# A change to a kernel

A Trainium2 kernel in raw Bass. Each change is traced through the code before it is run; then its result is given, and at the end why.

## The inputs

From the reference program:

~~~python
D_MODEL = 2048
BATCH = 1
SEQ = 256
DEPTH = 1
HYENA_WIDTH = 1024
HYENA_ORDER = 2
HYENA_EMB = 33
HYENA_FILTER_HIDDEN = 64
HYENA_FAST_DECAY = 0.3
HYENA_SLOW_DECAY = 1.5
HYENA_TARGET = 1e-2
MLSTM_WIDTH = 1024
MLSTM_HEADS = 4
MLSTM_HEAD_DIM = MLSTM_WIDTH // MLSTM_HEADS
MLSTM_CHUNK = 128
N_MLSTM_GATES = 4 * MLSTM_HEADS
SHORT_CONV = 3
SHORT_CONV_CH = 3 * HYENA_WIDTH + 2 * MLSTM_WIDTH
IN_COLS = SHORT_CONV_CH + 2 * MLSTM_WIDTH + N_MLSTM_GATES + 2 * D_MODEL
FFN_HIDDEN = -(-8 * D_MODEL // (3 * 256)) * 256
RMS_EPS = 1e-6
GLA_HEADS = 4
GLA_DK = D_MODEL // 16
GLA_DV = D_MODEL // 8
GLA_GATE_RANK = 16
GLA_GATE_TAU = 16.0
GLA_CHUNK = 64
CONV_WIDTH = 4
NSA_HEADS = 8
NSA_KV_HEADS = 2
NSA_GROUP = NSA_HEADS // NSA_KV_HEADS
NSA_HEAD_DIM = 128
CMP_BLOCK = 32
CMP_STRIDE = 16
CMP_HIDDEN = 128
SEL_BLOCK = 64
SEL_TOPK = 16
WINDOW = 512
Q_BLOCK = 128
D_FF = -(-8 * D_MODEL // (3 * 256)) * 256
EPS = 1e-6
NEG = -1e30
GLA_QK = GLA_HEADS * GLA_DK
def setup_inputs(seed=0):
    out = dict(first_inputs(seed))
    for name, value in second_inputs(seed + 1).items():
        if name != "x":
            out[name + "_2"] = value
    return out
def setup_inputs(seed=0):
    import zlib
    import numpy as np
    out = dict(_drawn_inputs(seed))
    spreads = {}
    factors = {'filt_freq1': 2.897,
     'attn_norm_g_2': 4.616,
     'gla_gate_w2_2': 3.555,
     'gla_gate_b_2': 171.818,
     'gla_norm_g_2': 6.566,
     'nsa_q_norm_g_2': 8.0,
     'nsa_kc_norm_g_2': 200.0,
     'nsa_ks_norm_g_2': 25.232,
     'nsa_kw_norm_g_2': 23.407,
     'cmp_k_pos_2': 8.0,
     'cmp_v_pos_2': 21.688,
     'ffn_norm_g_2': 13.413}
    for name, (base, spread) in spreads.items():
        noise = np.random.default_rng([zlib.crc32(name.encode()), seed]).standard_normal(out[name].shape)
        drawn = base * np.exp(spread * noise) if base else spread * noise
        out[name] = jnp.asarray(drawn.astype(out[name].dtype))
    for name, factor in factors.items():
        out[name] = (out[name] * factor).astype(out[name].dtype)
    return out
~~~

## The kernel

This version passes the check below. Parts that the changes do not touch are left out, as marked.

~~~python
from contextlib import ExitStack
import math
import numpy as np
import concourse.bass as bass
from concourse import mybir
F32 = mybir.dt.float32
F32R = mybir.dt.float32r
I32 = mybir.dt.int32
U8 = mybir.dt.uint8
U16 = mybir.dt.uint16
ALU = mybir.AluOpType
ACT = mybir.ActivationFunctionType
AX = mybir.AxisListType
T = 256
KB = 1024
NEG = -1.0e30
EPS = 1e-6
RU = 16
SU = 8
# ... lines 20 to 30 stand in the diff
    n = 0
    for name, k in (("norm1", 16), ("norm2", 16), ("normf", 16), ("attn", 16), ("ffn", 16),
                    ("cw0", 40), ("cw1", 40), ("cw2", 40), ("cb", 40), ("hb", 16),
                    ("gw0", 16), ("gw1", 16), ("gw2", 16), ("gw3", 16), ("gb", 4), ("gng", 2),
# ... lines 35 to 40 left out
class Signal:
    def __init__(self, sem):
        self.sem, self.n, self.at, self.counted = sem, 0, {}, None
    def restart(self):
        self.n, self.at, self.counted = 0, {}, self.at
    def mark(self, *steps):
        self.n += 1
        for s in steps:
            s = s if isinstance(s, tuple) else (s,)
            assert s not in self.at, s
            self.at[s] = self.n
        return self.sem, 1
    def done(self, *step):
        if self.counted is None:
            return self.sem, 1
        return self.sem, self.counted[step]
    def has(self, *step):
        return self.counted is not None and step in self.counted
# ... lines 59 to 79 left out
    def tiles(self, n):
        for k in range(n):
            yield k
            self.i += 1
            self.passed.update(self.marks.get(self.i, ()))
            self.due += self.rate
            while self.due >= 1.0:
                self.due -= 1.0
                next(self.side, None)
# ... lines 89 to 92 left out
def build(nc, A, out):
    with ExitStack() as ctx:
        def sem(name):
            return ctx.enter_context(nc.semaphore(name))
        wt, m, hy, ml, gl, ns = stages = [
            Stage(sem, n) for n in ("weights", "main", "hyena", "mlstm", "gla", "nsa")]
# ... lines 99 to 105 stand in the diff
        def at(name, shape, dt, off):
            return nc.alloc_sbuf_tensor_at(name, shape, dt, offset=off)
        def bump(name, shape, dt=F32):
            t = at(name, shape, dt, cur[0])
# ... lines 110 to 112 left out
        WH = bump("WH", [128, NSPL, SU * 128], F32R)
        WL = bump("WL", [128, NSPL, SU * 128], F32R)
        hn_off = cur[0]
        HNH = bump("HNH", [128, 16, T], F32R)
        HNL = bump("HNL", [128, 16, T], F32R)
        HNP = at("HNP", [128, 4, 8, T], U16, hn_off)
# ... lines 119 to 131 left out
        cur[0] = xt_off = (cur[0] + 511) // 512 * 512
        XT = bump("XT", [128, 16, T])
        X = at("X", [128, 2, 2048], F32, xt_off)
        arena = cur[0]
        limit = nc.sbuf_usable_end
        def ar(name, shape, kb, dt=F32):
# ... lines 138 to 143 stand in the diff
        def sb(turn):
            return PB[3 + turn % 5]
# ... lines 146 to 150 left out
        def f32(ap):
            return ap.bitcast(F32)
# ... lines 153 to 169 left out
        def flat(x):
            return x.rearrange("p a n -> p (a n)")
# ... lines 172 to 226 left out
        MXP = at("MXP", [128, 4, 8, T], U16, arena + 8 * KB)
        MXF = ar("MXF", [128, 16, T], 44)
# ... lines 229 to 240 stand in the diff
        ZP = at("ZP", [128, 2, 2, 512], U16, arena + 88 * KB)
        ZTP = at("ZTP", [128, 8, T], U16, arena + 40 * KB)
# ... lines 243 to 308 left out
        both_halves = order.index(("w_in2", 4))
        summed, wider = {}, set()
        for stage, name in ((1, "w_gu"), (3, "w_gu2")):
            for j in range(1, 11):
# ... lines 313 to 319 stand in the diff
            slots = NSPL + MORE if n in wider else NSPL
            if n in summed:
                splits += [((*summed[n], i), 16 * n + t, slots) for t, i in STARTS.items()]
            elif n - 1 not in summed and name != "w_cmp":
                splits += [((2 * n + half,), 16 * n + 8 * half, slots) for half in range(2)]
        slot, slot_before, first_in_slot, due, tile = {}, {}, {}, {}, 0
        held = [(-1, None)] * (NSPL + MORE)
        for s, (key, first, slots) in enumerate(splits):
            place = min(range(slots), key=lambda p: held[p][0])
            slot[key], slot_before[key] = place, held[place][1]
            if place >= NSPL and held[place][0] < s - 50:
                first_in_slot[key] = 1 if first < 16 * order.index(("w_gu2", 0)) else 3
            held[place] = s, key
            if s > 10:
                tile = max(tile, splits[s - slots + 1][1], first - 24 if slots == NSPL else 0)
# ... lines 335 to 344 left out
            return RAW[:, raw_place[n], :] if raw_place[n] < NRAW else RAWX[:, :]
# ... lines 346 to 354 stand in the diff
        half = SU * 128
        def source(key):
            if len(key) == 1:
                n, k = divmod(key[0], 2)
                return raw_at(n)[:, k * half:(k + 1) * half]
            gate, up = (raw_at(n) for n in pair_of(*key[:3]))
            x, k = {"b11": (gate, 0), "b21": (gate, 1), "b22": (up, 1), "t1": (up, 0), "t2": (up, 1), "t3": (gate, 0),
                    "t4": (gate, 1)}[BLOCKS[key[3]]]
            return x[:, k * half:(k + 1) * half]
        def low_of(key):
            raw, hi = source(key), wh(key)
            if key[0] // 2 != both_halves or len(key) > 1:
                return wl(key), raw, f32(hi)
            raw, hi = (x.rearrange("p (t s c) -> p t s c", s=2, c=64)[:, :, 1, :] for x in (raw, hi))
# ... lines 369 to 371 left out
        def low_half(*key):
            return (wt.pool if by_pool(key) else wt.dve).done("wl", *key)
        NT = {}
# ... lines 375 to 432 left out
        def sync(e):
            w = Walk()
            def raw(n):
# ... lines 436 to 441 left out
                elif p in summed:
# ... lines 443 to 449 stand in the diff
                    e.wait_ge(*low_half(2 * p))
                    e.wait_ge(*low_half(2 * p + 1))
                e.dma_start(raw_at(n), A[name][i]).then_inc(raw_landed[raw_place[n]], 16)
            def tiles(n):
                for k in w.tiles(n):
                    for n in raw_due.get(w.i, ()):
                        raw(n)
                    yield k
            def run(n):
                for _ in tiles(n):
                    pass
            def filter_loads(q):
# ... lines 462 to 464 left out
                e.dma_start(WIN[:, :, :, :], A["win"][qt]).then_inc(landed["win"], 16)
                if q:
                    e.wait_ge(*hy.dve.done("w3l", q - 1))
                e.dma_start(W3[:, :, :], A["filt_w3"][:, o, :, qt * 256:(qt + 1) * 256]).then_inc(landed["w3"], 16)
            def values_turned(blk):
# ... lines 470 to 472 left out
                e.dma_start(VPT[:, :, :, :, :].rearrange("p s k c n -> p (s k c) n"),
                            VP[:, :, :, :, :].rearrange("p s k c n -> p (s k c n)"),
                            transpose=True).then_inc(landed["values"], 16)
# ... lines 476 to 492 left out
            def mlstm():
                e.wait_ge(*hy.dve.done("end"))
                e.dma_start(MSK[:, :, :, :], A["mmask"]).then_inc(landed["mmask"], 16)
                e.dma_start(SEL[:, :, :], A["sel4"]).then_inc(landed["sel4"], 16)
                yield from idle(49)
            def first_half(n):
                e.dma_start(RAW[:, n, 0:half], A["w_in_a"][n][:, 0:half]).then_inc(landed[f"first{2 * n}"], 16)
# ... lines 500 to 533 left out
            def projected_turned(g):
                for h in range(2):
                    e.wait_ge(*m.act.done("pr planes", g, h))
                    e.dma_start(PRT[:, :, h * 128:h * 128 + 128], PRP[:, h, :, :].rearrange("p s n -> p (s n)"),
                                transpose=True).then_inc(landed["projected"], 16)
# ... lines 539 to 548 left out
            for g in range(4):
                e.dma_start(X[:, :, columns(g)], A["x"][:, :, columns(g)]).then_inc(landed[f"xx{g}"], 16)
            def turned_by_dma(dst, planes, *name):
                if by_dma.index(name):
                    e.wait_ge(*turn_before(*name))
                for h in range(2):
                    e.wait_ge(*m.act.done("planes", *name, h))
                    e.dma_start(dst[:, :, h * 128:h * 128 + 128], planes[:, h, :, :].rearrange("p s n -> p (s n)"),
                                transpose=True).then_inc(landed["planes"], 16)
# ... lines 558 to 569 stand in the diff
                for k in tiles(96):
                    if g and k == 4:
# ... lines 572 to 581 left out
            for g in range(4):
                if g >= 2:
# ... lines 584 to 589 stand in the diff
                    if g == 0 and k == 60:
                        e.wait_ge(*turn_landed("z", 1, 10))
                        gains(0)
                        gains(1)
                    if g and k == 36:
                        if g == 1:
                            e.wait_ge(*wt.pe.done("nt", NT["gu1"] + 43))
                        turned_by_dma(HNP[:, g - 1, :, :], TMP, "hn", 2, g - 1)
            e.wait_ge(*wt.pe.done("nt", NT["dn1"] + 7))
            e.dma_start(LM4[:, :, :], A["lmask"]).then_inc(landed["lmask"], 16)
            e.dma_start(RST[:, :], A["reset"]).then_inc(landed["reset"], 16)
            e.dma_start(GW2[:, :], A["gla_gate_w2"]).then_inc(landed["gw2"], 16)
            e.dma_start(AM[:, :], A["amask"]).then_inc(landed["amask"], 16)
            e.dma_start(POS[:, :, :], A["posT"]).then_inc(landed["pos"], 16)
            e.dma_start(CW2[:, :, :], A["cmp_w2"]).then_inc(landed["cw2"], 16)
            e.dma_start(SUM4[:, :], A["sum4"]).then_inc(landed["sum4"], 16)
            e.dma_start(CM[:, :, :, :], A["cmask"]).then_inc(landed["cmask"], 16)
            run(9 * 16)
            w.marks = second_marks(w.i)
            w.beside(second(w, other_levels(), other_outputs(), other_compression(), other_heads(w)), 1.3)
            for name, j, first, of in SECOND:
                run(of)
# ... lines 612 to 616 left out
                            e.wait_ge(*wt.pe.done("nt", NT["nq1"] + 1))
                        turned_by_dma(HNP[:, g - 1, :, :], XP, "hn", 3, g - 1)
# ... lines 619 to 624 stand in the diff
                for h in range(2):
                    e.wait_ge(*m.dve.done("x", "dn2", g, h))
                    e.dma_start(out[:, h, columns(g)], X[:, h, columns(g)]).then_inc(stored, 16)
            e.wait_ge(stored, 128)
        def tensor(e):
# ... lines 630 to 643 left out
            def ntile(o, hi, lo, ks, steps, ready=None, hooks={}):
                for n in w.tiles(len(ks)):
# ... lines 646 to 649 left out
                    last, end = n == len(ks) - 1, r == SU - 1
                    if ready:
                        ready(k)
                    if r == 0:
                        e.wait_ge(*low_half(u))
                    e.matmul(o, wh((u,))[:, c], hi[:, k, :], start=n == 0, stop=False)
                    t = e.matmul(o, wh((u,))[:, c], lo[:, k, :], start=False, stop=last)
                    if last or end:
                        t.then_inc(*wt.pe.mark(*(steps if last else ()), *([("unit", u)] if end else ())))
            def tile_row(nt, n=16, ready=None, hooks={}):
                main_free(nt)
                ntile(mb(nt)[:, 0:T], HNH, HNL, range(n), [("nt", nt)], ready, hooks)
# ... lines 662 to 664 left out
            def first_group(banks):
                ready = hn_ready(0)
                for n in w.tiles(64):
# ... lines 668 to 671 left out
                    for r in range(2):
# ... lines 673 to 676 left out
                        for h in range(2):
                            o, x = banks[h][:, 0:512], slice(h * 128, (h + 1) * 128)
                            if h == 0 and (r == 0 or u < 2):
                                e.wait_ge(*wt.act.done("wh", u, *([r] if u < 2 else [])))
# ... lines 681 to 688 left out
            def group(nt, hi, lo, K, ready=None, hooks={}, banks=None, part=None, in_turn=False):
                first, count = part or (0, 4 * K)
                for n in w.tiles(count):
# ... lines 692 to 695 left out
                    h, pair = divmod(q // 4, 2) if p == K // 4 - 1 or p == 0 and not in_turn else (q // 4 % 2, q // 8)
# ... lines 697 to 702 left out
                    for r in range(2):
# ... lines 704 to 706 left out
                        if h == 0 and r == 0:
                            e.wait_ge(*wt.act.done("wh", u))
                        e.matmul(o, hi[:, k, x], WH[:, s, c], start=k == 0, stop=False)
                        e.matmul(o, lo[:, k, x], WH[:, s, c], start=False, stop=False)
                        if h == 0 and r == 0:
                            e.wait_ge(*low_half(u))
                        t = e.matmul(o, hi[:, k, x], WL[:, s, c], start=False, stop=k == K - 1)
                    steps = ([("nt", nt + h)] if k == K - 1 else []) + ([("unit", u)] if h else [])
                    if steps:
                        t.then_inc(*wt.pe.mark(*steps))
            def summed_group(stage, j, gu):
                nt = NT[gu] + 4
                banks = {2: mb(nt), 3: mb(nt + 1), 4: mb(nt + 2), 1: PB[3], 5: PB[4], 6: PB[5], 7: PB[6], 8: PB[7]}
                def bank_free(q):
                    if j > 1:
                        e.wait_ge(*(m.act if q == 1 else m.dve).done("taken", stage, j - 1, q))
                    elif q in (2, 3, 4):
                        main_free(nt + q - 2)
                    else:
# ... lines 726 to 758 stand in the diff
                        if n % 4:
# ... lines 760 to 772 stand in the diff
                            t = e.matmul(banks[q][:, :], HNH[:, k, x], wl((u,))[:, c], start=False, stop=k == 15)
                        steps = ([("product", stage, j, q)] if k == 15 else []) + ([("unit", u)] if h else [])
                        if j == 10 and q == 8 and k == 15:
                            steps.append(("nt", nt + 39))
# ... lines 777 to 783 stand in the diff
                    for h in range(2):
# ... lines 785 to 791 left out
            def turn_x(stage, step, g):
                turn(("hn", stage), X, g, lambda h: e.wait_ge(*m.dve.done(*step, g, h)))
# ... lines 794 to 845 left out
            def hyena():
# ... lines 847 to 855 left out
                for blk in range(8):
# ... lines 857 to 870 left out
                    banks = [wide_bank("bu", blk, 0), wide_bank("bu", blk, 1)]
# ... lines 872 to 1025 left out
            def values(h):
# ... lines 1027 to 1188 left out
            for name, j, first, of in SECOND:
# ... lines 1190 to 1199 left out
                elif name == "cmp":
# ... lines 1201 to 1204 left out
                    for l in w.tiles(of):
                        l += first
                        p, r = divmod(w.i, RU)
                        if r == 0:
                            e.wait_ge(*raw_is_there(p))
# ... lines 1210 to 1230 left out
            ffn(3, "mn", "gu2", "dn2")
        def scalar(e):
            w = Walk()
            def high(*key):
                if key in ((2,), (4,)):
# ... lines 1236 to 1249 stand in the diff
                    for key in due.get(w.i, ()):
                        high(*key)
                    yield k
            def run(n):
                for _ in tiles(n):
                    pass
            def normed(stage, k, gain, x, scale=True):
                e.activation(HNH[:, k, :], x, ACT.Copy, scale=vec(gain, k)).then_inc(*m.act.mark(("hn", stage, k)))
            def filter_high(q):
                e.wait_ge(landed["w3"], 16 * (q + 1))
# ... lines 1260 to 1267 left out
            def values_split(blk):
                j = 2 * (blk % 4)
                if blk:
                    e.wait_ge(landed["values"], 16 * blk)
# ... lines 1272 to 1542 left out
            def projected(g, hs=range(2)):
# ... lines 1544 to 1579 left out
            def short_conv(g, k):
                at = {0: 17, 1: 9}.get(g, 6)
                if k in (at, at + 3):
                    projected_split(g, (k - at) // 3)
                at = {4: 39, 9: 39}.get(g, 42)
# ... lines 1585 to 1724 left out
            def ffn(stage, before, gain, gu, dn):
# ... lines 1726 to 1731 left out
                    joined(ZF[:, k:k + 2, :], ZTP, q, "z", stage, j)
# ... lines 1733 to 1740 stand in the diff
                        *m.act.mark(("hd", stage, j, 0), ("hd", stage, j, 1)))
                def sums_rounded():
                    e.wait_ge(*m.dve.done("sums made", stage))
                    e.activation(flat4(SAH[:, :, :, :]), flat4(SAF[:, :, :, :]), ACT.Copy).then_inc(
                        *m.act.mark(("sums", stage)))
                for k in tiles(64):
                    if k == 4 and stage == 1:
                        x_normed(stage, gain, 2)
                    if k == 18:
                        normed_turned(stage, gain, 3)
# ... lines 1751 to 1771 stand in the diff
                            hidden_joined(j - 1, (k - 74) // 8)
# ... lines 1773 to 1801 left out
            def evicted(name, nt, g=0, last=None):
                for h in range(2):
                    e.wait_ge(*wt.pe.done("nt", nt + h))
                    if last:
                        e.wait_ge(*m.pe.done(*last, 1))
# ... lines 1807 to 1948 left out
            ffn(3, "mn", "ffn", "gu2", "dn2")
        def vector(e):
            w = Walk()
            def low(*key):
                if by_pool(key):
                    return
                to, raw, hi = low_of(key)
                e.wait_ge(*wt.act.done("wh", *key))
# ... lines 1957 to 1970 stand in the diff
                    e.wait_ge(*wt.dve.done("sum", *s, 4))
                    e.tensor_tensor(b11, b22, b11, ALU.subtract).then_inc(*wt.dve.mark(("sum", *s, i)))
                if BLOCKS[i] == "t4":
                    e.wait_ge(*low_half(*s, 1))
                    e.wait_ge(*wt.dve.done("sum", *s, 4))
                    e.tensor_tensor(b21, b22, b21, ALU.add).then_inc(*wt.dve.mark(("sum", *s, i)))
            def tiles(n):
# ... lines 1978 to 1985 stand in the diff
                    pass
            def normed(stage, k, gain, x):
                e.wait_ge(*m.act.done("hn", stage, k))
                e.scalar_tensor_tensor(out=HNL[:, k, :], in0=x, scalar=vec(gain, k), in1=f32(HNH[:, k, :]),
# ... lines 1990 to 1994 left out
            def conv_outer(g, q):
# ... lines 1996 to 2001 left out
                for i, j in enumerate(js):
                    y = b[:, 256 * i:256 * i + 256]
                    e.scalar_tensor_tensor(out=y[:, 1:T], in0=TAP[:, 2 * q + i, 0:T - 1], scalar=vec("cw0", j),
                                           in1=y[:, 1:T], op0=ALU.mult, op1=ALU.add).then_inc(*m.dve.mark(("ct", j)))
                for i, j in enumerate(js):
                    y = b[:, 256 * i:256 * i + 256]
                    e.wait_ge(*m.dve.done("ct", j))
                    e.scalar_tensor_tensor(out=conv_to(j)[:, 0:T - 1], in0=TAP[:, 2 * q + i, 1:T], scalar=vec("cw2", j),
                                           in1=y[:, 0:T - 1], op0=ALU.mult, op1=ALU.add).then_inc(*m.dve.mark())
                    e.tensor_copy(conv_to(j)[:, T - 1:T], y[:, T - 1:T]).then_inc(
                        *m.dve.mark(("conv", j), *([frees("pr", g, q)] if i else [])))
            def filters(q):
                for c in range(2):
                    e.wait_ge(*hy.pe.done("fw", q, c))
                    if c == 0:
                        e.wait_ge(landed["win"], 16 * (q + 1))
# ... lines 2018 to 2146 left out
            def mlstm():
# ... lines 2148 to 2162 left out
                for i in range(2):
                    back = slice(None, None, -1) if i else slice(None)
# ... lines 2165 to 2171 left out
                for i in range(2):
                    back = slice(None, None, -1) if i else slice(None)
# ... lines 2174 to 2224 left out
                for h in range(4):
# ... lines 2226 to 2231 left out
                    for i in range(2):
                        for c in range(2):
                            last = i == 1 and c == 1
# ... lines 2235 to 2285 left out
            def levels():
# ... lines 2287 to 2294 left out
                def before(lv):
# ... lines 2296 to 2390 left out
            def values(h):
                e.wait_ge(*ns.act.done("mn", h))
                e.tensor_tensor(MNL[:, h, :], bank("values", h)[:, 0:T], f32(MNH[:, h, :]), ALU.subtract).then_inc(
                    *ns.dve.mark(("mn", h), frees("values", h)))
# ... lines 2395 to 2540 left out
            for g in range(1, 10):
                for k in tiles(64):
                    if g == 1 and k == 6:
                        token_rstd(0)
                    at = {1: 64, 5: 45}.get(g, 48)
# ... lines 2546 to 2609 left out
            def residual(name, g, hs=range(2)):
                for h in hs:
                    nt = NT[name] + 2 * g + h
                    e.wait_ge(*wt.pe.done("nt", nt))
                    e.tensor_tensor(X[:, h, columns(g)], mb(nt)[:, 0:512], X[:, h, columns(g)], ALU.add).then_inc(
# ... lines 2615 to 2627 left out
            for g in range(4):
# ... lines 2629 to 2634 left out
                for h in range(2):
# ... lines 2636 to 2641 left out
                    e.tensor_tensor(MIX[:, h, columns(g)], SIG[:, h, :], MIX[:, h, columns(g)], ALU.add).then_inc(
# ... lines 2643 to 2655 left out
            def ffn(stage, before, gain, gu, dn):
# ... lines 2657 to 2660 left out
                                    ALU.subtract).then_inc(*m.dve.mark(("hd", stage, j, 0), ("hd", stage, j, 1)))
                def row_sums():
# ... lines 2663 to 2674 stand in the diff
                    e.wait_ge(*m.dve.prev())
                    e.tensor_tensor(s3, s1, a11, ALU.subtract).then_inc(*m.dve.mark())
                    e.wait_ge(*m.dve.prev())
                    e.tensor_tensor(s0, s3, a12, ALU.add).then_inc(*m.dve.mark(("sums made", stage)))
                def row_sums_low():
                    e.wait_ge(*m.act.done("sums", stage))
# ... lines 2681 to 2703 stand in the diff
                def gate_summed(j, h):
                    nt, q = NT[gu] + 4, (2, 4)[h]
                    e.wait_ge(*wt.pe.done("product", stage, j, q))
                    e.wait_ge(*m.dve.done("taken", stage, j, 5))
                    e.tensor_tensor(SIG[:, h, :], SIG[:, h, :], mb(nt + q - 2)[:, 0:512], ALU.add).then_inc(
                        *m.dve.mark(("taken", stage, j, q), *([("free", nt + (39, 0, 38)[q - 2])] if j == 10 else [])))
                def up_summed(j):
                    nt = NT[gu] + 4
                    for h in range(2):
                        q = (3, 8)[h]
                        e.wait_ge(*wt.pe.done("product", stage, j, q))
                        e.tensor_tensor(UPS[:, h, :], UPS[:, h, :], (PB[7] if h else mb(nt + 1))[:, 0:512], ALU.add).then_inc(
# ... lines 2716 to 2722 left out
                for k in tiles(64):
# ... lines 2724 to 2731 left out
                        normed_turned(stage, gain, 3)
                    if k == 44:
# ... lines 2734 to 2742 stand in the diff
                    e.wait_ge(*m.act.done("silu", stage, 0, h))
                    e.scalar_tensor_tensor(out=SIG[:, h, :], in0=mb(nt)[:, 0:512], scalar=RTOK[:, h:h + 1],
                                           in1=SIG[:, h, :], op0=ALU.mult, op1=ALU.mult).then_inc(
                                               *m.dve.mark(("z", stage, 0, h), ("free", nt)))
                for j in range(1, 11):
                    for k in tiles(128):
                        products_summed(j, k)
                        if k in (114, 116):
                            gate_summed(j, (k - 114) // 2)
                        if j == 10 and k in (105, 113):
# ... lines 2753 to 2758 stand in the diff
                        if g == 0 and k == 96:
                            remainder(10)
                        if g and stage == 1 and k in (70, 74):
# ... lines 2762 to 2767 stand in the diff
                        for h in range(2):
                            e.wait_ge(*m.act.done("sq", 2, 0, g, h))
                            e.tensor_tensor(X[:, h, columns(g)], X[:, h, columns(g)], GNF[:, g % 2, :],
                                            ALU.mult).then_inc(*m.dve.mark(("xn", g, h)))
            ffn(1, "wo", "norm2", "gu1", "dn1")
            def conv_earlier(name, g, q):
                b, js = bank(name, g, q), [4 * g + 2 * q + i + (8 if name == "vg" else 0) for i in range(2)]
                e.wait_ge(*m.act.done("c4", js[1]))
                for tap in range(1, 4):
                    for i, j in enumerate(js):
# ... lines 2778 to 2780 left out
                        e.scalar_tensor_tensor(out=y[:, tap:T], in0=b[:, 256 * i:256 * i + T - tap],
                                               scalar=vec(f"gw{3 - tap}", j), in1=y[:, tap:T], op0=ALU.mult,
                                               op1=ALU.add).then_inc(*m.dve.mark(
                                                   ("c", j) if tap == 3 else ("tap", j, tap),
                                                   *([frees(name, g, q)] if tap == 3 and i else [])))
            e.wait_ge(landed["lmask"], 16)
            e.tensor_copy(LM[:, :, :], LM4[:, :, :]).then_inc(*m.dve.mark("lm"))
            for k in tiles(64):
# ... lines 2789 to 2795 left out
                if k == 44:
                    e.wait_ge(*m.act.done("sq", 2, 1, 3, 1))
                    e.tensor_reduce(MS[:, :, :], SSQ[:, :, :, :], AX.X, ALU.add).then_inc(*m.dve.mark(("ms", 2)))
# ... lines 2799 to 2838 left out
            def blocks(x):
# ... lines 2840 to 2844 left out
                for g in range(2):
                    win = bank("kc", 0, x)[:, 256 * g:256 * g + 256].rearrange("p (n l) -> p l n", l=16)
                    for half in range(2):
                        ls = slice(half * 16, (half + 1) * 16)
                        last = g == 1 and half == 1
# ... lines 2850 to 2917 left out
        def gpsimd(e):
            w = Walk()
            def low(*key):
                if not by_pool(key):
                    return
                to, raw, hi = low_of(key)
                e.wait_ge(*wt.act.done("wh", *key))
                e.tensor_tensor(to, raw, hi, ALU.subtract).then_inc(*wt.pool.mark(("wl", *key)))
            def tiles(n):
                for k in w.tiles(n):
                    if w.i == 49:
                        low(9)
                    for key in due.get(w.i - 1, ()):
                        low(*key)
                    yield k
            def run(n):
                for _ in tiles(n):
                    pass
# ... lines 2936 to 3027 left out
            run(16 * 8)
            run(22 * 64)
            run(16 * 44)
# ... lines 3031 to 3033 left out
        for stage in stages:
# ... lines 3035 to 3037 left out
        block.scalar(scalar)
# ... lines 3039 to 3044 stand in the diff
        for d in range(4):
            yield 8 * j + d
            yield 8 * j + 4 + d
def tiles(w, kt=None):
    K, N = w.shape
    t = w.reshape(K // 128, 128, N // 128, 128).transpose(2, 0, 1, 3)
    return t.reshape(-1, 128, 128)
def units(t):
    return np.ascontiguousarray(t.reshape(-1, RU, 128, 128).transpose(0, 2, 1, 3)).reshape(-1, 128, RU * 128)
def groups(*ws):
    parts = []
    for w in ws:
        K, N = w.shape
# ... lines 3058 to 3063 left out
def consts():
# ... lines 3065 to 3069 left out
    C, S = np.cos(ang), np.sin(ang)
# ... lines 3071 to 3081 left out
    win = np.exp((-tl * np.abs(d)[None, :]).astype(f)).astype(np.float32)
# ... lines 3083 to 3119 left out
    c["sum4"] = np.tile(np.eye(32, dtype=np.float32), (4, 1))
# ... lines 3121 to 3206 left out
~~~

## The check

Each version is built for the chip and then run in the instruction-level simulator with its race detector on. The run must end, and the outputs must be finite and agree with the reference within bounds. A version can fail by a data race, a semaphore race, a deadlock, NaN or inf, wrong values, a read of memory that it has not written, or a refusal by the build. The simulator fills memory that was never written with NaN and refuses most reads of bytes that still belong to an earlier tile.

## Change 1, to the kernel above

~~~diff
--- before.py
+++ after.py
@@ -20,11 +20,9 @@
 NRAW = 3
 NSPL = 4
 MORE = 3
-BLOCKS = ("b11", "b21", "b22", "t1", "t2", "t3", "t4")
-BANK_OF = (1, 2, 3, 5, 6, 7, 4)
-SUMMED = (1,)
-FIRST_PLAIN = 0
-SUM_BEHIND = {0: 3, 2: 4, 3: 5, 4: 6}
+BLOCKS = ("b11", "b21", "t1", "b22", "t2", "t3", "t4")
+BANK_OF = (1, 2, 5, 3, 6, 7, 4)
+SUM_BEHIND = {0: (2,), 3: (4, 5), 4: (6,)}
 STARTS = {(32 * i + 6) // 7: i for i in range(7)}
 VECS = {}
 def vec_layout():
@@ -99,7 +97,7 @@
         raw_landed = [sem(f"raw_landed{i}") for i in range(NRAW + 1)]
         landed = {n: sem(f"{n}_landed") for n in (
             "vec", "x0", "x1", "x2", "x3", "x4", "x5", "x6", "x7", "x8", "raw0", "raw1", "first2", "first4", "norm1", "xtok0", "xtok1", "wg", "xx0", "xx1", "xx2", "xx3", "gain0", "gain1", "ident", "df", "dg", "zt", "fw1", "fw2",
-            "win", "w3", "mmask", "sel4", "lmask", "reset", "gw2", "planes", "projected", "values", "amask", "pos", "cw2", "cmask", "sum4")}
+            "win", "w3", "mmask", "sel4", "lmask", "reset", "gw2", "planes", "projected", "values", "amask", "pos", "cw2", "cmask", "sum4", "x away", "x back")}
         stored = sem("stored")
         base = (nc.sbuf_base + 511) // 512 * 512
         cur = [base]
@@ -138,6 +136,7 @@
             off = arena + int(kb * KB)
             assert off + int(np.prod(shape[1:])) * 4 <= limit, name
             return at(name, shape, dt, off)
+        AWAY = nc.dram_tensor("away", (128, 2, 2048), F32).ap()
         PB = [nc.alloc_psum_tensor(f"PB{i}", [128, 512], F32) for i in range(8)]
         def mb(nt):
             return PB[nt % 3]
@@ -229,12 +228,11 @@
         XP = at("XP", [128, 2, 2, 512], U16, arena + 60 * KB)
         HDH = ar("HDH", [128, 44, T], 0, F32R)
         HDL = ar("HDL", [128, 44, T], 44, F32R)
-        SAH = ar("SAH", [128, 4, 2, 128], 0, F32R)
-        SAL = ar("SAL", [128, 4, 2, 128], 4, F32R)
-        SAF = ar("SAF", [128, 4, 2, 128], 4)
-        HNS = ar("HNS", [128, 4, T], 8)
-        WHX = ar("WHX", [128, MORE, SU * 128], 8, F32R)
-        WLX = ar("WLX", [128, MORE, SU * 128], 20, F32R)
+        SAH = ar("SAH", [128, 4, 6, 128], 0, F32R)
+        SAL = ar("SAL", [128, 4, 6, 128], 12, F32R)
+        SAF = ar("SAF", [128, 4, 6, 128], 12)
+        HNS = ar("HNS", [128, 12, T], 24)
+        WX = [at(f"WX{i}", [128, 2, SU * 128], F32R, (arena + 24 * KB, xt_off, xt_off + 8 * KB)[i]) for i in range(MORE)]
         RAWX = ar("RAWX", [128, RU * 128], 32)
         UPS = ar("UPS", [128, 2, 512], 88)
         GNF = ar("GNF", [128, 2, 512], 88)
@@ -313,7 +311,7 @@
                 for d in range(4):
                     n = order.index((name, 8 * j + d))
                     wider.update((n, n + 1))
-                    if d in SUMMED:
+                    if d in steps_summed(j):
                         summed[n] = stage, j, d
         splits = []
         for n, (name, i) in enumerate(order):
@@ -346,9 +344,9 @@
         def raw_is_there(n):
             return raw_landed[raw_place[n]], 16 * raw_count[n]
         def wh(key):
-            return WH[:, slot[key], :] if slot[key] < NSPL else WHX[:, slot[key] - NSPL, :]
+            return WH[:, slot[key], :] if slot[key] < NSPL else WX[slot[key] - NSPL][:, 0, :]
         def wl(key):
-            return WL[:, slot[key], :] if slot[key] < NSPL else WLX[:, slot[key] - NSPL, :]
+            return WL[:, slot[key], :] if slot[key] < NSPL else WX[slot[key] - NSPL][:, 1, :]
         def pair_of(stage, j, d):
             n = order.index(({1: "w_gu", 3: "w_gu2"}[stage], 8 * j + d))
             return n, n + 1
@@ -443,7 +441,7 @@
                     e.wait_ge(*low_half(*summed[p], 5))
                     e.wait_ge(*low_half(*summed[p], 6))
                 elif p - 1 in summed:
-                    e.wait_ge(*low_half(*summed[p - 1], 3))
+                    e.wait_ge(*low_half(*summed[p - 1], 2))
                     e.wait_ge(*low_half(*summed[p - 1], 4))
                     e.wait_ge(*wt.dve.done("sum", *summed[p - 1], 6))
                 elif p >= 0:
@@ -558,12 +556,19 @@
             def gate_up(stage, before):
                 for j in range(11):
                     for k in tiles(128):
+                        if j == 0 and k == 50:
+                            for h in range(2):
+                                e.wait_ge(*m.dve.done("x", before, 3, h))
+                            e.dma_start(AWAY[:, :, :], X[:, :, :]).then_inc(landed["x away"], 16)
                         if j and k == 36:
                             if j == 1:
                                 e.wait_ge(*wt.pe.done("nt", NT[before] + 7))
                             else:
                                 e.wait_ge(*m.act.done("joined", "z", stage, j - 2, 1))
                             turned_by_dma(ZTP, ZP, "z", stage, j - 1)
+            def x_back(stage):
+                e.wait_ge(*wt.pe.done("nt", NT[{1: "gu1", 3: "gu2"}[stage]] + 43))
+                e.dma_start(X[:, :, :], AWAY[:, :, :]).then_inc(landed["x back"], 16)
             def gains(g):
                 e.dma_start(GNF[:, g % 2, :], A["normf"][:, columns(g)]).then_inc(landed[f"gain{g % 2}"], 16)
             for g in range(4):
@@ -584,6 +589,8 @@
                     e.wait_ge(*m.dve.done("xn", g - 2, 1))
                     gains(g)
                 for k in tiles(4 * 44):
+                    if g == 0 and k == 12:
+                        x_back(1)
                     if g == 0 and k == 28:
                         e.wait_ge(*m.act.done("joined", "z", 1, 9, 1))
                         turned_by_dma(ZTP, ZP, "z", 1, 10)
@@ -619,6 +626,8 @@
             gate_up(3, "mn")
             for g in range(4):
                 for k in tiles(4 * 44):
+                    if g == 0 and k == 12:
+                        x_back(3)
                     if g == 0 and k == 28:
                         e.wait_ge(*m.act.done("joined", "z", 3, 9, 1))
                         turned_by_dma(ZTP, ZP, "z", 3, 10)
@@ -726,33 +735,38 @@
                         for turn in range(w.turn - 4, w.turn + 1):
                             side_free(turn + 5)
                 def left(i, d, r):
-                    k = 2 * SUMMED.index(d) + r
+                    k = 2 * d + r
                     if BLOCKS[i] in ("b11", "b21", "t4"):
                         k, x = 4 * d + r + (2 if i else 0), slice(128, 256) if i == 6 else slice(0, 128)
                         return HNH[:, k, x], HNL[:, k, x]
                     c = {"b22": 0, "t1": 1, "t3": 2, "t2": 3}[BLOCKS[i]]
                     return SAH[:, c, k, :], SAL[:, c, k, :]
+                last, begun = steps_summed(j)[-1], set()
+                def first(q):
+                    if q in begun:
+                        return False
+                    bank_free(q)
+                    begun.add(q)
+                    return True
                 def seven(d):
                     for n in w.tiles(32):
                         if n not in STARTS:
                             continue
                         i = STARTS[n]
                         key, q = (stage, j, d, i), BANK_OF[i]
-                        if q in (1, 5, 6, 7):
-                            bank_free(q)
+                        start = first(q)
                         if j == 1 and i == 2:
                             e.wait_ge(*m.act.done("sums", stage))
                             e.wait_ge(*m.dve.done("sums", stage))
                         e.wait_ge(*wt.act.done("wh", *key))
                         for r in range(2):
                             (hi, lo), c = left(i, d, r), slice(r * 512, (r + 1) * 512)
-                            e.matmul(banks[q][:, :], hi, wh(key)[:, c], start=r == 0 and q in (1, 5, 6, 7),
-                                     stop=False)
+                            e.matmul(banks[q][:, :], hi, wh(key)[:, c], start=start and r == 0, stop=False)
                             e.matmul(banks[q][:, :], lo, wh(key)[:, c], start=False, stop=False)
                             if r == 0:
                                 e.wait_ge(*low_half(*key))
                             t = e.matmul(banks[q][:, :], hi, wl(key)[:, c], start=False,
-                                         stop=r == 1 and q in (1, 5, 6, 7))
+                                         stop=d == last and r == 1 and q in (1, 5, 6, 7))
                         t.then_inc(*wt.pe.mark(("unit", *key)))
                 def plain(d):
                     for n in w.tiles(32):
@@ -760,13 +774,12 @@
                             continue
                         up, pair, h = n // 16, n // 8 % 2, n // 4 % 2
                         u, q, x = (w.i - n % 8) // SU, ((2, 4), (3, 8))[up][h], slice(h * 128, (h + 1) * 128)
-                        if d == FIRST_PLAIN and pair == 0:
-                            bank_free(q)
+                        start = first(q)
                         if h == 0:
                             e.wait_ge(*wt.act.done("wh", u))
                         for r in range(2):
                             k, c = 4 * d + 2 * pair + r, slice(r * 512, (r + 1) * 512)
-                            e.matmul(banks[q][:, :], HNH[:, k, x], wh((u,))[:, c], start=k == 4 * FIRST_PLAIN, stop=False)
+                            e.matmul(banks[q][:, :], HNH[:, k, x], wh((u,))[:, c], start=start and r == 0, stop=False)
                             e.matmul(banks[q][:, :], HNL[:, k, x], wh((u,))[:, c], start=False, stop=False)
                             if h == 0 and r == 0:
                                 e.wait_ge(*low_half(u))
@@ -777,7 +790,7 @@
                         if steps:
                             t.then_inc(*wt.pe.mark(*steps))
                 for d in range(4):
-                    (seven if d in SUMMED else plain)(d)
+                    (seven if d in steps_summed(j) else plain)(d)
             def turn(name, src, g, wait):
                 for q in range(2):
                     b = wide_bank(*name, g, q)
@@ -1236,14 +1249,15 @@
                     e.wait_ge(landed[f"first{key[0]}"], 16)
                 elif len(key) == 1:
                     e.wait_ge(*raw_is_there(key[0] // 2))
-                elif key[3] < 3:
-                    e.wait_ge(*raw_is_there(pair_of(*key[:3])[key[3] // 2]))
+                elif BLOCKS[key[3]][0] == "b":
+                    e.wait_ge(*raw_is_there(pair_of(*key[:3])[BLOCKS[key[3]] == "b22"]))
                 else:
                     e.wait_ge(*wt.dve.done("sum", *key))
                 if slot_before[key]:
                     e.wait_ge(*wt.pe.done("unit", *slot_before[key]))
                 if key in first_in_slot:
                     e.wait_ge(*m.dve.done("sums", first_in_slot[key]))
+                    e.wait_ge(landed["x away"], 16 * (first_in_slot[key] + 1) // 2)
                 e.activation(wh(key), source(key), ACT.Copy).then_inc(*wt.act.mark(("wh", *key)))
             def tiles(n):
                 for k in w.tiles(n):
@@ -1733,8 +1747,8 @@
                 def rounded(j):
                     e.wait_ge(*m.act.done("joined", "z", stage, j, 1))
                     if j == 0:
-                        e.wait_ge(*wt.pe.done("unit", stage, 10, SUMMED[-1], 6))
-                    if j == 2:
+                        e.wait_ge(*wt.pe.done("unit", stage, 10, steps_summed(10)[-1], 6))
+                    if j == 6:
                         e.wait_ge(*wt.pe.done("product", stage, 10, 8))
                     k = 4 * j
                     e.activation(flat(HDH[:, k:k + 4, :]), flat(ZF[:, k:k + 4, :]), ACT.Copy).then_inc(
@@ -1751,21 +1765,22 @@
                         token_squares(stage, ("x", before), 3)
                     if k == 40:
                         token_root(stage)
-                    if k == 54:
-                        sums_rounded()
                 for h in range(2):
                     nt = NT[gu] + h
                     e.wait_ge(*wt.pe.done("nt", nt))
                     e.wait_ge(*m.dve.done("rstd", stage))
                     e.activation(SIG[:, h, :], mb(nt)[:, 0:512], ACT.Silu, scale=RTOK[:, h:h + 1]).then_inc(
                         *m.act.mark(("silu", stage, 0, h), ("free", nt)))
-                run(64)
+                for k in tiles(64):
+                    if k == 6:
+                        sums_rounded()
                 for j in range(1, 11):
+                    last = steps_summed(j)[-1]
                     for k in tiles(128):
                         if k == 16:
                             hidden_split(j - 1)
-                        if k == 50:
-                            e.wait_ge(*wt.pe.done("unit", stage, j, SUMMED[-1], 0))
+                        if k == 32 * last + 18:
+                            e.wait_ge(*wt.pe.done("unit", stage, j, last, 0))
                             e.wait_ge(*m.act.done("planes", "z", stage, j - 1, 1))
                             e.activation(SIG[:, 0, :], PB[3][:, :], ACT.Copy).then_inc(*m.act.mark(("taken", stage, j, 1)))
                         if k in (74, 82):
@@ -1957,14 +1972,14 @@
                 e.tensor_tensor(to, raw, hi, ALU.subtract).then_inc(*wt.dve.mark(("wl", *key)))
             def weight_sum(stage, j, d, i):
                 s = stage, j, d
-                b11, b21, b22, b12 = (source((*s, b)) for b in range(4))
+                b11, b21, b12, b22 = (source((*s, b)) for b in range(4))
                 if BLOCKS[i] == "t1":
                     for n in pair_of(*s):
                         e.wait_ge(*raw_is_there(n))
                     e.tensor_tensor(b12, b11, b12, ALU.add).then_inc(*wt.dve.mark(("sum", *s, i)))
                 if BLOCKS[i] == "t2":
-                    e.wait_ge(*low_half(*s, 2))
-                    e.wait_ge(*wt.dve.done("sum", *s, 3))
+                    e.wait_ge(*low_half(*s, 3))
+                    e.wait_ge(*wt.dve.done("sum", *s, 2))
                     e.tensor_tensor(b22, b12, b22, ALU.add).then_inc(*wt.dve.mark(("sum", *s, i)))
                 if BLOCKS[i] == "t3":
                     e.wait_ge(*low_half(*s, 0))
@@ -1978,8 +1993,8 @@
                 for k in w.tiles(n):
                     for key in due.get(w.i - 1, ()):
                         low(*key)
-                        if len(key) > 1 and key[3] in SUM_BEHIND:
-                            weight_sum(*key[:3], SUM_BEHIND[key[3]])
+                        for i in SUM_BEHIND.get(key[3], ()) if len(key) > 1 else ():
+                            weight_sum(*key[:3], i)
                     yield k
             def run(n):
                 for _ in tiles(n):
@@ -2663,12 +2678,12 @@
                     e.wait_ge(*wt.pe.done("nt", NT[before] + 7))
                     e.wait_ge(*m.act.done("hn", stage, 11))
                     e.wait_ge(*m.dve.done("hn", stage, 11))
-                    k = 4 * SUMMED[0]
-                    y, z = flat(HNH[:, k:k + 4, :]), flat(HNL[:, k:k + 4, :])
-                    e.tensor_tensor(flat(HNS[:, :, :]), f32(y), f32(z), ALU.add).then_inc(*m.dve.mark())
-                    x = HNS[:, :, :].rearrange("p (s r) n -> p s r n", s=2)
-                    a11, a12, a21, a22 = (x[:, s, :, 128 * h:128 * h + 128] for h in range(2) for s in range(2))
-                    s0, s1, s2, s3 = (SAF[:, c, :, :] for c in range(4))
+                    for k in (0, 4, 8):
+                        x, y, z = (flat(v[:, k:k + 4, :]) for v in (HNS, HNH, HNL))
+                        e.tensor_tensor(x, f32(y), f32(z), ALU.add).then_inc(*m.dve.mark())
+                    x = HNS[:, :, :].rearrange("p (d s r) n -> p d s r n", d=3, s=2)
+                    a11, a12, a21, a22 = (x[:, :, s, :, 128 * h:128 * h + 128] for h in range(2) for s in range(2))
+                    s0, s1, s2, s3 = (SAF[:, c, :, :].rearrange("p (d r) n -> p d r n", d=3) for c in range(4))
                     e.wait_ge(*m.dve.prev())
                     e.tensor_tensor(s1, a21, a22, ALU.subtract).then_inc(*m.dve.mark())
                     e.tensor_tensor(s2, a11, a21, ALU.subtract).then_inc(*m.dve.mark())
@@ -2681,23 +2696,24 @@
                     x, y, z = (flat4(v[:, :, :, :]) for v in (SAL, SAF, SAH))
                     e.tensor_tensor(x, y, f32(z), ALU.subtract).then_inc(*m.dve.mark(("sums", stage)))
                 def products_summed(j, k):
-                    b = {5: PB[4], 6: PB[5], 7: PB[6]}
-                    if k == 64:
+                    b, last = {5: PB[4], 6: PB[5], 7: PB[6]}, steps_summed(j)[-1]
+                    k -= 32 * last
+                    if k == 32:
                         e.wait_ge(*m.act.done("taken", stage, j, 1))
-                        e.wait_ge(*wt.pe.done("unit", stage, j, SUMMED[-1], 4))
+                        e.wait_ge(*wt.pe.done("unit", stage, j, last, 4))
                         e.tensor_tensor(SIG[:, 1, :], SIG[:, 0, :], b[6][:, :], ALU.add).then_inc(
                             *m.dve.mark(("taken", stage, j, 6)))
-                    if k == 68:
+                    if k == 36:
                         e.wait_ge(*turn_landed("z", stage, j - 1))
                         e.wait_ge(*m.dve.done("taken", stage, j, 6))
                         e.tensor_tensor(UPS[:, 0, :], b[5][:, :], SIG[:, 1, :], ALU.subtract).then_inc(
                             *m.dve.mark(("u2", stage, j)))
-                    if k == 72:
-                        e.wait_ge(*wt.pe.done("unit", stage, j, SUMMED[-1], 5))
+                    if k == 40:
+                        e.wait_ge(*wt.pe.done("unit", stage, j, last, 5))
                         e.wait_ge(*m.dve.done("u2", stage, j))
                         e.tensor_tensor(SIG[:, 1, :], SIG[:, 1, :], b[7][:, :], ALU.add).then_inc(
                             *m.dve.mark(("taken", stage, j, 7)))
-                    if k == 76:
+                    if k == 44:
                         e.wait_ge(*m.dve.done("taken", stage, j, 7))
                         e.tensor_tensor(UPS[:, 1, :], b[5][:, :], SIG[:, 1, :], ALU.subtract).then_inc(
                             *m.dve.mark(("taken", stage, j, 5)))
@@ -2734,9 +2750,9 @@
                         token_rstd(stage)
                     if k == 48:
                         row_sums()
-                    if k == 60:
+                for k in tiles(64):
+                    if k == 11:
                         row_sums_low()
-                run(64)
                 for h in range(2):
                     nt = NT[gu] + 2 + h
                     e.wait_ge(*wt.pe.done("nt", nt))
@@ -2753,6 +2769,8 @@
                             remainder((k - 105) // 8)
                     up_summed(j)
                 for g in range(4):
+                    if g == 0:
+                        x_back = landed["x back"], 16 * (stage + 1) // 2
                     for k in tiles(4 * 44):
                         if g == 0 and k % 16 == 7 and k < 128:
                             remainder(k // 16 + 2)
@@ -2762,6 +2780,7 @@
                             x_joined(2, g - 1, (k - 70) // 4)
                         if g and stage == 1 and k == 88:
                             x_remainder(2, "attn", g - 1)
+                    e.wait_ge(*x_back)
                     residual(dn, g)
                     if stage == 1:
                         e.wait_ge(landed[f"gain{g % 2}"], 16 * (g // 2 + 1))
@@ -3039,6 +3058,8 @@
         block.vector(vector)
         block.gpsimd(gpsimd)
         block.sync(sync)
+def steps_summed(j):
+    return (1,) if j % 2 else (0, 2)
 def gate_up_order():
     yield from range(8)
     for j in range(1, 11):
~~~

### Trace

1. Hunks in order.
- Constants: `BLOCKS` reordered (t1 index 2, b22 index 3), with `BANK_OF` and `SUM_BEHIND` to match; `SUMMED` and `FIRST_PLAIN` go.
- Semaphores "x away" and "x back"; DRAM tensor `AWAY` (128, 2, 2048).
- Arena: `SAH`, `SAL`, `SAF` grow to 12 KB, `HNS` to 12 KB; `WHX`/`WLX` become `WX[0..2]`, two of them on X.
- `summed` by `steps_summed(j)`: odd j (1,), even j (0, 2).
- sync: reload waits, X saved at k == 50, restored at k == 12 of the down pass.
- tensor: `left`, `first(q)`, start and stop flags.
- scalar: raw wait by block name, "x away" wait, moved roundings.
- vector: `weight_sum`, `row_sums`, `products_summed` shifted by 32*last, wait on `x_back`.

2. Renumbering. `source` goes by name: b11 gate 0, b21 gate 1, t1 up 0, b22 up 1. `b11, b21, b12, b22 = source(0..3)` therefore gives gate 0, gate 1, up 0, up 1. Banks by name: b11 1, b21 2, t1 5, b22 3, t2 6, t3 7, t4 4, the same pairs as before. `left` tests `i == 6` for t4 and `2 if i` for b21/t4; both hold. Closed.

3. In-place sums. t1 follows low(0) and overwrites up 0, which no other split needs. t2 overwrites up 1 after `low_half(*s, 3)` and sum 2. t3 overwrites gate 0 after low 0 and sum 4; sum 4 itself waited for sum 2, which read gate 0. t4 overwrites gate 1 after low 1 and sum 4. Each low waits for its `wh`, so ACT's raw reads are covered too. `SUM_BEHIND` 3 issues 4 then 5, and 4 issues 6; every wait points at earlier work. Reload of gate waits for lows 5 and 6; reload of up waits for lows 2 and 4 and sum 6, the last reader of t2. Closed.

4. Arena in KB: `SAH` 0-12, `SAL`/`SAF` 12-24, `HNS` 24-36, `WX[0]` 24-32, `RAWX` 32-40. Each WX entry is 2*1024*4 = 8 KB; entries 1 and 2 fill X's 16 KB exactly. `HNS` under `WX[0]`: the first high into an extra slot waits for `m.dve.done("sums", ...)`, after every read of `HNS`. `HNS` 32-36 also lies under `RAWX`. Does the first DMA into `RAWX` wait for the sums? The opening lines of `raw(n)` and the `raw_due` table are left out, so this stays unproved. The overlap is new and the printed part of that function adds no wait for it.

5. Timing of that overlap. The first wide split starts at tile 128 of group 0, and its high is due at tile 96, which `tile` had already reached with the split before. Row sums are issued at DVE tile 48, `sums_rounded` at ACT tile 64+6 = 70, `row_sums_low` at 64+11 = 75. All precede tile 96, so the ACT wait on "sums" cannot form a cycle.

6. X as weight storage. Can ACT write `WX[1]` while X is read? "x away" waits for `("x", before, 3, h)`, and the first high in each extra slot waits 16*(1+1)//2 = 16 in stage 1 and 16*4//2 = 32 in stage 3. The Trainium skill's DMA page says a full increment means the data has landed, so the copy is complete. The PE transposes of X group 3 feed `normed_turned(stage, gain, 3)`, which ACT performs at k == 18, before tile 96. ACT's own token squares precede too, and DVE waits for them in `token_rstd` before it marks the "sums" that the first high in each extra slot waits for. Closed.

7. Restore. `x_back` waits for NT+43, marked on the last matmul of j = 10 (q 8, k 15). PE had waited for the `wh` marks, and ACT for "x away", so `AWAY` is written before it is read. Down units have `slots == NSPL`, so nothing new enters WX. DVE waits 16 or 32 before `residual`. The second save needs stage 3's x, which follows DVE's first x_back wait, so the `AWAY` write and the semaphore are ordered. At k == 12, sync stalls until gate/up ends; its z 9 transpose was issued at k == 36 of j = 10, so PE needs nothing from behind the stall in the printed lines. Closed.

8. PE flags. j = 1: plain d 0 begins banks 2, 4, 3, 8; seven d 1 begins 1, 5, 6, 7. j = 2: seven d 0 begins 1, 2, 5, 3, 6, 7, 4; plain d 1 begins only 8. j = 10 is the same. `start and r == 0` gives one start per bank and group, as the PSUM page of the Trainium skill requires. Banks 1, 5, 6, 7 stop on d == last; 2, 3, 4, 8 stop at k 15, always plain d 3. Closed.

9. Bank release. In j = 2, bank 2 begins at n 5 and bank 3 at n 14; both need DVE's taken marks of j = 1. DVE takes bank 2 at k 114 and bank 3 after k 127, each once its product ends. Neither waits on PE of j = 2. Closed.

10. Evictions for even j: ACT at 64+18 = 82, DVE at 96, 100, 104, 108, all before `gate_summed` at 114. PE's t2 starts at 64+19, t3 at 64+23. Accumulating both steps before combining is linear, so the result holds. Bank 5 is read after unit 4, which follows unit 2. Closed.

11. Row sums. `HNS` index is 4d+2s+r, split as (d s r); `SAF` index is 2d+r, and `left` reads `k = 2 * d + r`. Operands have three free dims, and the skill's scalar-operand page lists tensor_tensor with three 3-D patterns. The wait on hn 11 covers k 0 to 11. j == 1, i == 2 is now t1, PE's first reader of `SAH`. Closed.

12. Rounding into `HDH`, 4 KB per j: j 0 to 5 cover `SAH`/`SAL` and wait for unit (10, 2, 6); j == 6 starts at 24 KB and waits for product (10, 8), covering `WX[0]` and `RAWX`. Is a cycle possible in group 10? Split t4 of d 2 starts at tile 92 and is due about tile 64. The ACT call site of `rounded(0)` is left out; DVE's remainder at 105 hints at a point past 64. No cycle appears.

13. Weighing. Indices, flags, waits and the X round trip agree. The riskiest new access that closes is ACT's write of `WX[1]` over X, closed by `e.wait_ge(landed["x away"], ...)`. What remains is `HNS` 32-36 KB under `RAWX`, guarded only by unprinted lines; a fault there would be a data race. The forecast is a pass, with that reservation.

Verdict before the run: it passes the check (chance of passing: 77 in 100).

### Result

The version failed with a data race.

~~~text
RaceCondition: Single-core race (core 0)
WRITE(RAWX_135) without proper synchronization with prior op READ(HNS_131) which is DVE instruction #581, but this WRITE is only synchronized with DVE instructions through #575. The current op is SDMA packets on HWDGE queue of SP (qSPDynamicHW) engines 0,1,2,3,4,5,6,7,8,9,10,11,12,13,14,15 (#211 on engine 0).
Prior Instruction I-20120 : DVE TensorTensor out=[dt.float32@SAF_130_set+1536:[[3072, 128], [1, 768]]] in=[dt.float32@HNS_131_set:[[3072, 128], [1024, 3], [256, 2], [1, 128]], dt.float32@HNS_131_set+128:[[3072, 128], [1024, 3], [256, 2], [1, 128]]] op=AluOpType.subtract  update:S[main_dve]++1
Current Instruction I-24193 :  SP DMACopy out=[dt.float32@RAWX_135_set:[[2048, 128], [1, 2048]]] in=[dt.float32@in_w_gu_set+2097152:[[2048, 128], [1, 2048]]] queue=qSPDynamicHW mode=Copy oob_is_err=True cce_op=AluOpType.bypass single_packet=False ant_dge_precooked=True  update:S[raw_landed3]+=16
~~~

## Trying a fix

Step 4 found this fault: `WRITE(RAWX_135)`, SP's load of `w_gu` unit 8 (offset 2097152 / 262144), meets `READ(HNS_131)`, DVE #581, the `s2` subtraction, synchronized only through #575. The load needs "sums made", which follows every `HNS` read; "sums" would also wait for rounding.

~~~diff
--- before.py
+++ after.py
@@ -448,4 +448,6 @@
                     e.wait_ge(*low_half(2 * p))
                     e.wait_ge(*low_half(2 * p + 1))
+                if raw_place[n] == NRAW and name in ("w_gu", "w_gu2"):
+                    e.wait_ge(*m.dve.done("sums made", 1 if name == "w_gu" else 3))
                 e.dma_start(raw_at(n), A[name][i]).then_inc(raw_landed[raw_place[n]], 16)
             def tiles(n):
~~~

"sums made" is marked on the last DVE operation that reads `HNS`, so both stages' loads into `RAWX` come after all its reads. The sums are issued at DVE tile 48 and need no `RAWX` data. A cycle would need SP to hold back behind this load a DMA that the sums depend on, such as an earlier unit or a transpose of X; units likely go in order, though `raw_due` is left out. A second fault in the round trip of X or the enlarged arena may still be hidden. Chance of passing: 72 in 100.

The patched version passed the check.

The pass confirms that a wait on "sums made" orders the `RAWX` loads after the `HNS` reads, and that the build has no cycle; it was not run on a chip. The patch cures the fault and keeps the new arena. It gives up the freedom to load `RAWX` before the row sums end. The unit order in the forecast was a guess at `raw_due`; the stage 3 wait was not tested alone.

## Why change 1 failed

The rule is the message's: a write must be ordered after the earlier read. Before the change `HNS` took 4 KB from 8 KB and ended at 12 KB, clear of `RAWX` at 32 KB, so no wait between them was needed. A chip is exposed too: the Trainium skill's overview calls unsynchronised concurrent access to one memory a real hazard. Whether the bytes would actually be hit there is not run.

The trace in hindsight. Step 4 reached the place and left it open: it asked whether the first DMA into `RAWX` waits for the sums. Step 13 then forecast "a pass, with that reservation", which assumed that some wait covered an overlap the change had just created.

The printed code pointed the other way. The passing kernel had no need of a wait on `row_sums` before that load. No hunk of change 1 adds one in `raw(n)`: its altered wait there only changes `low_half(*summed[p - 1], 3)` to index 2, a weight split. The printed waits of other engines on DVE's "sums" are ACT's, under `if key in first_in_slot`, and PE's in `seven`, under `if j == 1 and i == 2`. ACT splits a block only after it is loaded, and PE multiplies it later still, so neither wait holds back the load. The patched version puts its wait on SP itself, in front of the DMA.

Step 5 is also misheaded: "Timing of that overlap" compares DVE and ACT tiles (48, 70, 75, 96) and never the tile at which SP issues the load. Its numbers bear on a cycle, not on this race.

To carry over. When a change enlarges or moves a buffer at a fixed arena offset, list every buffer that its new byte range newly meets and, for each pair of accesses of which at least one is a write, find what orders the later after the earlier, such as a wait, direct or through a chain, or an explicit drain, that the later engine or queue passes before its access. A wait on ACT, downstream of a DMA, does not order that DMA.
